# A change to a kernel

A Trainium2 kernel in raw Bass. Each change is traced through the code before it is run; then its result is given, and at the end why.

## The inputs

From the reference program:

~~~python
D_MODEL = 1024
BATCH = 1
SEQ = 256
DEPTH = 4
N_MIXERS = 3
SB_HEADS = 16
SB_HEAD_DIM = D_MODEL // SB_HEADS
SB_BLOCK = 128
SSD_EXPAND = 2
SSD_D_INNER = SSD_EXPAND * D_MODEL
SSD_HEAD_DIM = 64
SSD_HEADS = SSD_D_INNER // SSD_HEAD_DIM
SSD_GROUPS = 8
SSD_HPG = SSD_HEADS // SSD_GROUPS
SSD_STATE = 128
SSD_CONV = 4
SSD_CHUNK = 128
SSD_CONV_DIM = SSD_D_INNER + 2 * SSD_GROUPS * SSD_STATE
SSD_IN_DIM = SSD_D_INNER + SSD_CONV_DIM + SSD_HEADS
SSD_NORM_GROUP = SSD_D_INNER // SSD_GROUPS
SC_WIDTH = 3
D_FF = 2816
RMS_EPS = 1e-6
N_SB_LAYERS = (DEPTH + 2) // 3
N_SSD_LAYERS = (DEPTH + 1) // 3
N_SC_LAYERS = DEPTH // 3
kernel_name = "hybrid_sb_ssd_shortconv_macaron"
_drawn_inputs = setup_inputs
def setup_inputs(seed: int = 0) -> dict:
    key = jax.random.key(seed)
    ks = jax.random.split(key, 24)
    f32 = jnp.float32
    def wn(k, shape, fan_in):
        return jax.random.normal(k, shape, f32) * (fan_in ** -0.5)
    def gain(k, shape):
        return 1.0 + 0.01 * jax.random.normal(k, shape, f32)
    dt0 = jnp.exp(jax.random.uniform(ks[14], (N_SSD_LAYERS, SSD_HEADS), f32)
                  * (np.log(0.1) - np.log(0.001)) + np.log(0.001))
    dt_bias = dt0 + jnp.log(-jnp.expm1(-dt0))
    return {
        "x": jax.random.normal(ks[0], (BATCH, SEQ, D_MODEL), f32),
        "ffn1_norm": gain(ks[1], (DEPTH, D_MODEL)),
        "ffn1_w_gu": wn(ks[2], (DEPTH, D_MODEL, 2 * D_FF), D_MODEL),
        "ffn1_w_down": wn(ks[3], (DEPTH, D_FF, D_MODEL), D_FF),
        "mix_norm": gain(ks[4], (DEPTH, D_MODEL)),
        "ffn2_norm": gain(ks[5], (DEPTH, D_MODEL)),
        "ffn2_w_gu": wn(ks[6], (DEPTH, D_MODEL, 2 * D_FF), D_MODEL),
        "ffn2_w_down": wn(ks[7], (DEPTH, D_FF, D_MODEL), D_FF),
        "sb_w_qkv": wn(ks[8], (N_SB_LAYERS, D_MODEL, 3 * D_MODEL), D_MODEL),
        "sb_w_o": wn(ks[9], (N_SB_LAYERS, D_MODEL, D_MODEL), D_MODEL),
        "ssd_w_in": wn(ks[10], (N_SSD_LAYERS, D_MODEL, SSD_IN_DIM), D_MODEL),
        "ssd_conv_w": wn(ks[11], (N_SSD_LAYERS, SSD_CONV, SSD_CONV_DIM), SSD_CONV),
        "ssd_conv_b": 0.01 * jax.random.normal(ks[12], (N_SSD_LAYERS, SSD_CONV_DIM), f32),
        "ssd_dt_bias": dt_bias,
        "ssd_a_log": jnp.log(jax.random.uniform(ks[15], (N_SSD_LAYERS, SSD_HEADS), f32, 1.0, 16.0)),
        "ssd_d": gain(ks[16], (N_SSD_LAYERS, SSD_HEADS)),
        "ssd_norm": gain(ks[17], (N_SSD_LAYERS, SSD_D_INNER)),
        "ssd_w_out": wn(ks[18], (N_SSD_LAYERS, SSD_D_INNER, D_MODEL), SSD_D_INNER),
        "sc_w_in": wn(ks[19], (N_SC_LAYERS, D_MODEL, 3 * D_MODEL), D_MODEL),
        "sc_conv_w": wn(ks[20], (N_SC_LAYERS, SC_WIDTH, D_MODEL), SC_WIDTH),
        "sc_w_out": wn(ks[21], (N_SC_LAYERS, D_MODEL, D_MODEL), D_MODEL),
        "final_norm": gain(ks[22], (D_MODEL,)),
    }
def setup_inputs(seed=0):
    import zlib
    import numpy as np
    out = dict(_drawn_inputs(seed))
    spreads = {}
    factors = {'ffn1_norm': 5.483,
     'mix_norm': 2.973,
     'ffn2_norm': 7.427,
     'ssd_conv_b': 26.811,
     'ssd_d': 64.0,
     'ssd_norm': 56.256,
     'final_norm': 31.819}
    for name, (base, spread) in spreads.items():
        noise = np.random.default_rng([zlib.crc32(name.encode()), seed]).standard_normal(out[name].shape)
        drawn = base * np.exp(spread * noise) if base else spread * noise
        out[name] = __import__('jax').numpy.asarray(drawn.astype(out[name].dtype))
    for name, factor in factors.items():
        out[name] = (out[name] * factor).astype(out[name].dtype)
    return out
~~~

## The kernel

This version passes the check below. Parts that the changes do not touch are left out, as marked.

~~~python
from contextlib import ExitStack
import concourse.bass as bass
from concourse import mybir
F32 = mybir.dt.float32
F32R = mybir.dt.float32r
ACT = mybir.ActivationFunctionType
ALU = mybir.AluOpType
P = 128
SEQ, D, DFF = 256, 1024, 2816
HALVES = SEQ // P
KD = D // P
NB = D // 512
QUARTERS = NB * HALVES
EPS = 1e-6
HEADS, HEAD_DIM = 16, 64
# ... lines 16 to 28 left out
def unit_col(u):
    return sum(256 if kind == "H" else 512 for kind in UNITS[:u])
def down_parts(u):
    return 1 if UNITS[u] == "H" else 2
def ffn_order():
    order, turned, waiting = [], {}, []
    for u, kind in enumerate(UNITS):
        own = {"P": ("G0", "G1", "U0", "U1"), "H": ("H0", "H1"),
               "S": ("B11", "A1", "B22", "A3", "B21", "A2", "A4")}[kind]
        own = [(u, name) for name in own]
        lead, head = {"P": (1, 2), "H": (1, 2), "S": (2, 3)}[kind]
# ... lines 40 to 45 left out
        if kind == "S" and UNITS[u - 1] == "H":
# ... lines 47 to 54 left out
    return order + waiting + [(u, f"D{j}") for j in range(down_parts(u))], turned
FFN_ORDER, TURNED_AFTER = ffn_order()
N_UNITS, N_SUMS = len(UNITS), UNITS.count("S")
HOME = {"A1": "B11", "A2": "B11", "A3": "B12", "A4": "B21"}
# ... lines 59 to 66 stand in the diff
          ("ffn", 3, 0), ("attention", 3, 1), ("ffn", 3, 1)]
BLOCKS = {"ffn": len(FFN_ORDER), "attention": 4 + 8 + 4, "ssd": 1 + 8 + 16 + 8, "conv": 16 + 4}
def build_trunk(nc, x, ffn1_norm, ffn1_w_gu, ffn1_w_down, mix_norm, ffn2_norm, ffn2_w_gu,
                ffn2_w_down, sb_w_qkv, sb_w_o, ssd_w_in, ssd_conv_w, ssd_conv_b, ssd_dt_bias,
                ssd_a_log, ssd_d, ssd_norm, ssd_w_out, sc_w_in, sc_conv_w, sc_w_out, final_norm,
                out):
    base, total = [], 0
    for kind, _, _ in PHASES:
        base.append(total)
        total += BLOCKS[kind]
    base.append(total)
# ... lines 78 to 83 left out
        return before(p, attention=1, ssd=1, conv=1)
    def raw_base(p):
        return before(p, ssd=3 * SSD_G, conv=2 * KD)
    def chan_base(p):
        return before(p, ssd=4 * SSD_G, conv=KD)
    def tap_base(p):
        return before(p, ssd=3 * 4 * SSD_G, conv=SC_W * KD)
# ... lines 91 to 93 left out
        return before(p, conv=KD)
    def mt_base(p):
        return before(p, attention=KD, ssd=SSD_G, conv=KD)
    def mtp_base(p):
        return before(p, attention=KD, ssd=SSD_G)
# ... lines 99 to 141 left out
    def block_columns(n):
        p = max(q for q in range(n_phases) if base[q] <= n)
        kind, i = PHASES[p][0], n - base[p]
# ... lines 145 to 154 left out
    def place(p, i, name, n_dmas):
        n = base[p] + i
# ... lines 157 to 160 left out
        if name in LAST_USE:
            last_op = base[p] + FFN_ORDER.index((FFN_ORDER[i][0], LAST_USE[name]))
# ... lines 163 to 166 left out
    for p, (kind, _, index) in enumerate(PHASES):
        for i in range(BLOCKS[kind]):
            n = base[p] + i
# ... lines 170 to 186 left out
    with ctx:
        ctx.enter_context(nc.allow_non_contiguous_dma(reason="parameter rows"))
        def sb(name, shape, dt=F32):
            return ctx.enter_context(nc.sbuf_tensor(name, shape, dt))
        def sem(name):
            return ctx.enter_context(nc.semaphore(name))
# ... lines 193 to 201 left out
        N_REST = SSD_INNER // P + SSD_CONV_DIM // P + SC_W * KD
        par = sb("par", [P, N_NORM + N_TAP + N_REST])
        ident = sb("ident", [P, P])
        ones = sb("ones", [P, P])
# ... lines 206 to 212 stand in the diff
        rstd = sb("rstd", [P, 2])
        half_rstd = sb("half_rstd", [P, 2])
        rstd_diag = sb("rstd_diag", [P, HALVES, P])
        rstd_row = sb("rstd_row", [P, SEQ])
# ... lines 217 to 244 left out
        z_soft = area(2 * 384).rearrange("p (b c) -> p b c", b=2)
        softplus = area(2 * 384).rearrange("p (b c) -> p b c", b=2)
        att = area(2 * 384).rearrange("p (b c) -> p b c", b=2)
# ... lines 248 to 268 left out
        dt_bias_bc = sb("dt_bias_bc", [P, SSD_HEADS])
        a_log_bc = sb("a_log_bc", [P, SSD_HEADS])
        d_bc = sb("d_bc", [P, SSD_HEADS])
        dts = sb("dts", [P, 9, CH])
# ... lines 273 to 278 stand in the diff
        dta_lo = sb("dta_lo", [P, CH], F32R)
        upper_r = sb("upper_r", [P, P], F32R)
        acum_t = sb("acum_t", [CH, P])
# ... lines 282 to 286 left out
        bank = [ctx.enter_context(nc.psum_tensor(f"bank{i}", [P, 512], F32)) for i in range(8)]
        up = bank[4:6]
        tb = bank[6:8]
        z_bank = bank[4:7]
# ... lines 291 to 304 left out
        const_zero = sem("const_zero")
        const_done = sem("const_done")
# ... lines 307 to 345 left out
        dt_copied, dt_turned = sem("dt_copied"), sem("dt_turned")
        xd_done = sem("xd_done")
        z_silu = sem("z_silu")
# ... lines 349 to 355 stand in the diff
        dt_act, dt_dve = sem("dt_act"), sem("dt_dve")
        cum2_ps, seg_done, decay_done = sem("cum2_ps"), sem("seg_done"), sem("decay_done")
        acum_t_done, seg_out = sem("acum_t_done"), sem("seg_out")
# ... lines 359 to 372 left out
        def acc_wait(eng, p, i):
            kind = PHASES[p][0]
            if i == 3:
                eng.wait_ge(block_used, base[p + 1])
            elif kind == "ffn":
                eng.wait_ge(acc_ready, before(p, ffn=3, attention=2, ssd=2, conv=2) + i + 1)
            elif i == 1:
                eng.wait_ge(block_used, base[p + 1] - 1)
# ... lines 381 to 402 left out
        def _(sp):
# ... lines 404 to 415 left out
            def load(m):
                p, i, name, _, slot, freed = loads[m]
                kind, layer, index = PHASES[p]
                if freed is not None:
                    sp.wait_ge(lo_done, freed + 1)
                    if slot >= SSD_STAGE_SLOTS and freed < base[after_ssd - 1] <= base[p]:
# ... lines 422 to 453 left out
            sp.dma_start(final_gain, final_norm.rearrange("(a d) -> a d", a=1).to_broadcast([P, D])).then_inc(gain_in, 16)
# ... lines 455 to 461 left out
        def _(pool):
            pool.memset(ident[:, :], 0.0).then_inc(const_zero, 1)
            pool.wait_ge(const_zero, 1)
            pool.affine_select(out=ident[:, :], in_=ident[:, :], compare_op=ALU.not_equal, fill=1.0,
                               base=0, pattern=[[-1, P]], channel_multiplier=1).then_inc(const_done, 1)
            pool.memset(neg_half[:, :], -0.5).then_inc(const_zero, 1)
            pool.memset(ones[:, :], 1.0).then_inc(const_zero, 1)
# ... lines 469 to 483 stand in the diff
            pool.dma_start(a_log_bc[:, :], ssd_a_log.to_broadcast([P, SSD_HEADS])).then_inc(bc_in, 16)
            pool.dma_start(d_bc[:, :], ssd_d.to_broadcast([P, SSD_HEADS])).then_inc(bc_in, 16)
            def root(mean, t, result, step_sem, first, done, scale):
                pool.tensor_scalar(t[:, 2:4], mean, scale, EPS, ALU.mult, ALU.add).then_inc(step_sem, 1)
                pool.wait_ge(step_sem, first)
                pool.tensor_tensor(result, t[:, 2:4], neg_half[:, :], ALU.pow).then_inc(done, 1)
            def phase_rstd(p):
                pool.wait_ge(sq_done, QUARTERS * (p + 1))
                pool.tensor_tensor(ms[:, 0:2], ss[:, 0:2], ss[:, 2:4], ALU.add).then_inc(rms_step, 1)
# ... lines 493 to 497 left out
                if PHASES[p][0] == "ffn":
                    pool.tensor_scalar(half_rstd[:, :], rstd[:, :], 0.5, None, ALU.mult).then_inc(half_done, 1)
# ... lines 500 to 502 left out
                for h in range(HALVES):
                    pool.tensor_scalar(rstd_diag[:, h, :], ident[:, :], rstd[:, h:h + 1], None,
                                       ALU.mult).then_inc(diag_done, 1)
# ... lines 506 to 513 left out
            def weight_sums(p):
                _, layer, index = PHASES[p]
                w_gu = (ffn1_w_gu, ffn2_w_gu)[index][layer]
                for u in range(N_UNITS):
# ... lines 518 to 522 left out
                    pool.dma_start(stage[other][:, :].rearrange("p (k c) -> p k c", k=4), b22,
                                   accum_op=ALU.add).then_inc(a3_in, 16)
                    pool.wait_ge(lo_done, base[p] + FFN_ORDER.index((u, "A1")) + 1)
                    pool.dma_start(stage[to][:, :].rearrange("p (k c) -> p k c", k=4), b22,
                                   accum_op=ALU.add).then_inc(a2_in, 16)
            for p in range(n_phases + 1):
# ... lines 529 to 531 left out
                if p < n_phases and PHASES[p][0] == "ssd":
# ... lines 533 to 539 left out
                    for q in range(4):
                        if q >= 1:
                            pool.wait_ge(block_used, base[p] + 4 + q)
                        rows_ = seg_rows[16 * q:16 * (q + 1), :].rearrange("(a h) l -> a (h l)", a=1)
                        pool.dma_start(decay[:, q // 2, 4 * (q % 2):4 * (q % 2 + 1), :, :].rearrange("p g r l -> p (g r l)"),
                                       rows_.to_broadcast([P, 16 * P])).then_inc(seg_in[q], 16)
                    for g in range(SSD_G):
# ... lines 547 to 550 left out
                        for c in range(2):
                            d = decay[:, c, g, :, :]
                            pool.tensor_tensor(d, d, cb[:, c:c + 1, :].to_broadcast([P, SSD_HPG, P]),
                                               ALU.mult).then_inc(wdec_done, 1)
                    y_root(SSD_G - 1)
        @block.scalar
        def _(act):
            def split(n):
                if n >= total:
                    return
                s, q, c = slot_of[n], n % SPLIT_SLOTS, block_columns(n)
                p = max(r for r in range(n_phases) if base[r] <= n)
                u, name = FFN_ORDER[n - base[p]] if PHASES[p][0] == "ffn" else (0, None)
                sums = sums_before(nth("ffn", p), u)
                if name in SUM_STEP:
                    act.wait_ge(w_summed, len(SUM_STEP) * sums + SUM_STEP[name])
                elif name == "A2":
                    act.wait_ge(a2_in, 16 * (sums + 1))
                elif name == "A3":
                    act.wait_ge(a3_in, 16 * (sums + 1))
                else:
                    act.wait_ge(stage_in[s], loaded[n])
                if n >= SPLIT_SLOTS:
                    act.wait_ge(block_used, n - SPLIT_SLOTS + 1)
                act.activation(w_hi[q][:, 0:c], stage[s][:, 0:c], ACT.Copy).then_inc(hi_done, 1)
# ... lines 576 to 611 left out
            def ffn(p):
                f, b0 = nth("ffn", p), base[p]
# ... lines 614 to 639 left out
                def released(u, name, i):
                    if name == "G1":
                        silu(u, i, 512, lambda h: bank[4 + h][:, :])
                    elif name == "H1":
                        silu(u, i, 256, lambda h: bank[4 + h][:, 0:256])
                    elif name == "B11":
                        part(p1, bank[4], i)
                    elif name == "A1":
                        part(p5, bank[5], i)
                    elif name == "A2":
# ... lines 650 to 653 left out
                def released_by_sums(u, name):
# ... lines 655 to 657 left out
                    elif name == "A4" and u == N_UNITS - 1:
# ... lines 659 to 670 left out
            def attention(p):
                a = nth("attention", p)
                b0 = base[p]
# ... lines 674 to 690 left out
                def attend(h):
                    act.wait_ge(log_att_done, HEADS * a + h + 1)
                    act.activation(att[:, h % 2, :], att[:, h % 2, :], ACT.Exp).then_inc(att_done, 1)
# ... lines 694 to 697 left out
                for j in range(4):
                    split(b0 + 8 + 2 * j)
                    for m in range(HEADS_PER_J):
                        h = HEADS_PER_J * j + m
                        H = HEADS * a + h
                        if h >= 5 and h % 2:
                            o_hi((h - 5) // 2)
                        act.wait_ge(z_ps, H + 1)
                        act.activation(z_soft[:, h % 2, :], z_bank[h % 3][:, 0:384], ACT.Abs).then_inc(abs_done, 1)
                        act.wait_ge(abs_done, H + 1)
                        act.activation(z_soft[:, h % 2, :], z_soft[:, h % 2, :], ACT.Exp, scale=-1.0).then_inc(exp_done, 1)
                        act.wait_ge(exp_done, H + 1)
# ... lines 710 to 722 stand in the diff
            def ssd(p):
                b0 = base[p]
                split(b0 + 2)
                rstd_row_copy(p)
# ... lines 727 to 838 left out
            def conv_mixer(p):
                b0 = base[p]
# ... lines 841 to 867 left out
        def _(dve):
            def split(n):
                if n >= total:
                    return
                s, q, c = slot_of[n], n % SPLIT_SLOTS, block_columns(n)
                dve.wait_ge(hi_done, n + 1)
                dve.tensor_tensor(w_lo[q][:, 0:c], stage[s][:, 0:c], w_hi[q][:, 0:c].bitcast(F32),
                                  ALU.subtract).then_inc(lo_done, 1)
            def by_column(columns, rest):
                return columns.unsqueeze(2).to_broadcast([P, columns.shape[1], rest])
            def update(p, i):
# ... lines 879 to 884 left out
                dve.scalar_tensor_tensor(xq, acc(i)[:, :], half_rstd[:, h:h + 1] if kind == "ffn" else 1.0, xq,
                                         ALU.mult, ALU.add).then_inc(x_updated, 1)
            def entry(p):
# ... lines 888 to 891 left out
                def gain(i):
                    n = i // 2
                    dve.wait_ge(xt_ps, QUARTERS * p + i + 1)
                    dve.tensor_tensor(xg[:, i, :].rearrange("p (k t) -> p k t", k=4),
                                      tb[i % 2][:, :].rearrange("p (k t) -> p k t", k=4),
                                      by_column(par[:, gains(p) + 4 * n:gains(p) + 4 * (n + 1)], P),
                                      ALU.mult).then_inc(xg_done, 1)
# ... lines 899 to 903 left out
                if kind is not None:
# ... lines 905 to 915 left out
                    split(base[p] + 1)
# ... lines 917 to 924 left out
                for h in range(HALVES):
                    for n in range(NB):
                        cols = slice(512 * n, 512 * (n + 1))
                        dve.scalar_tensor_tensor(xn[:, h, cols], x_res[:, h, cols], rstd[:, h:h + 1],
                                                 final_gain[:, cols], ALU.mult, ALU.mult).then_inc(xn_done, 1)
            def ffn(p):
                f, b0 = nth("ffn", p), base[p]
                def hidden(u, i, cols, source):
                    for h in range(HALVES):
                        dve.wait_ge(silu_done, 2 * (N_UNITS * f + u) + h + 1)
                        dve.wait_ge(block_used, b0 + i + 1)
                        dve.tensor_tensor(hid[:, h, 0:cols], source(h), sg[:, h, 0:cols], ALU.mult).then_inc(gated, 1)
                def hidden_summed(u, h):
                    dve.wait_ge(silu_done, 2 * (N_UNITS * f + u) + h + 1)
                    dve.wait_ge(part_summed, 5 * sums_before(f, u) + (2, 5)[h])
                    dve.tensor_tensor(hid[:, h, :], hid[:, h, :], sg[:, h, :], ALU.mult).then_inc(gated, 1)
# ... lines 941 to 949 left out
                def weight_sum(u, name):
# ... lines 951 to 955 left out
                    elif name == "A3":
                        dve.wait_ge(stage_in[home[p, u, "B22"][0]], home[p, u, "B22"][1])
                        to, a, b = w("B12"), w("B22"), w("B12")
                    elif name == "A2":
# ... lines 960 to 966 left out
                    dve.tensor_tensor(to, a, b, ALU.add).then_inc(w_summed, 1)
                def x_sums():
                    for i, (a, b, op) in enumerate(((xg[:, 1, :], xg[:, 3, :], ALU.subtract),
                                                    (x_sum[:, 0, :], xg[:, 0, :], ALU.subtract),
                                                    (xg[:, 0, :], xg[:, 1, :], ALU.subtract),
                                                    (xg[:, 2, :], x_sum[:, 1, :], ALU.add))):
# ... lines 973 to 981 left out
                def released(u, name, i):
                    if name == "U1":
                        hidden(u, i, 512, lambda h: bank[6 + h][:, :])
                    elif name == "H1":
                        hidden(u, i, 256, lambda h: bank[4 + h][:, 256:512])
                    elif name == "A3":
                        dve.wait_ge(block_used, b0 + i + 1)
                        part_sum(u, p57, p5, bank[6][:, :], 2, ALU.subtract)
                    elif name == "B21":
                        dve.wait_ge(block_used, b0 + i + 1)
                        part_sum(u, hid[:, 0, :], bank[7][:, :], p1, 1, ALU.add)
                    elif name == "A2":
# ... lines 994 to 996 left out
                    elif name == "A4":
                        dve.wait_ge(block_used, b0 + i + 1)
                        part_sum(u, hid[:, 1, :], bank[6][:, :], p16, 3, ALU.add)
# ... lines 1000 to 1008 left out
                for i in range(len(FFN_ORDER)):
# ... lines 1010 to 1015 left out
                    if i + 2 < len(FFN_ORDER):
# ... lines 1017 to 1019 left out
                        elif name == "A3" and not BY_DMA:
                            weight_sum(u, "A2")
                        elif name == "B21":
# ... lines 1023 to 1025 left out
            def attention(p):
                a, b0 = nth("attention", p), base[p]
                for i in range(2, 8):
                    split(b0 + i)
                def qk_scale(j, c):
                    if c < 2:
                        dve.wait_ge(qk_ps, 3 * (4 * a + j) + 2)
                    else:
                        dve.wait_ge(block_used, b0 + 4 + 2 * j + 2)
                    qk = bank[c // 2][:, SEQ * (c % 2):SEQ * (c % 2 + 1)]
                    if c < 2:
                        dve.scalar_tensor_tensor(q_t[:, j % 2, c, :], qk, HEAD_DIM ** -0.5,
                                                 rstd_row[:, :], ALU.mult, ALU.mult).then_inc(qk_done, 1)
                        return
                    if j == 0:
                        dve.wait_ge(padded, 3 * a + 1)
                    for e in range(2):
                        r = slice(HEAD_DIM * e, HEAD_DIM * (e + 1))
                        mm = dve.tensor_tensor(k_t[r, j % 2, c % 2, e, :], qk[r, :], rstd_row[r, :], ALU.mult)
# ... lines 1045 to 1056 stand in the diff
                                      mt_hi[:, pair, :].bitcast(F32), ALU.subtract).then_inc(mt_lo_done, 1)
                dve.wait_ge(row_done, rows_before(p) + 1)
# ... lines 1059 to 1093 stand in the diff
            def ssd(p):
                b0 = base[p]
                split(b0 + 2)
                row = lambda k: dts[:, k, :]
                both = lambda v: v.unsqueeze(1).to_broadcast([P, 2, SSD_HEADS])
                pair = lambda v: v.rearrange("p (c h) -> p c h", c=2)
                dve.wait_ge(row_done, rows_before(p) + 1)
                for i in range(QUARTERS):
                    h = i % 2
                    x4 = xg[:, i, :].rearrange("p (k t) -> p k t", k=4)
                    dve.tensor_tensor(x4, x4, rstd_row[:, h * P:(h + 1) * P].unsqueeze(1).to_broadcast([P, 4, P]),
                                      ALU.mult).then_inc(xs_scaled, 1)
# ... lines 1106 to 1111 left out
                for h in range(HALVES):
                    cols = slice(SSD_HEADS * h, SSD_HEADS * (h + 1))
                    mm = dve.scalar_tensor_tensor(row(0)[:, cols], bank[1][:, cols], rstd[:, h:h + 1], dt_bias_bc[:, :],
                                                  ALU.mult, ALU.add)
                mm.then_inc(dt_dve, 1)
                dve.wait_ge(dt_act, 3)
                chain(dt_dve, 2, dve.tensor_scalar(row(4), row(2), 1.0, None, ALU.add))
# ... lines 1119 to 1121 left out
                chain(dt_dve, 6, dve.tensor_tensor(row(5), row(1), row(2), ALU.mult))
                chain(dt_dve, 7, dve.scalar_tensor_tensor(row(4), row(0), 0.0, row(3), ALU.max, ALU.add))
                chain(dt_dve, 8, dve.tensor_tensor(row(6), row(4), row(5), ALU.add))
                dve.wait_ge(dt_act, 4)
                dve.scalar_tensor_tensor(pair(row(0)), pair(row(6)), -1.0, both(dts[:, 8, 0:SSD_HEADS]),
                                         ALU.mult, ALU.mult).then_inc(dt_dve, 1)
                chain(dta_split, 1, dve.tensor_scalar(upper_r[:, :], upper[:, :], 1.0, None, ALU.mult))
                dve.wait_ge(dt_dve, 9)
                chain(dta_split, 2, dve.tensor_scalar(dta_hi[:, :], row(0), 1.0, None, ALU.mult))
# ... lines 1131 to 1153 left out
                def taps(g, c0):
                    for i in range(1, SSD_CONV):
                        for c in (c0, c0 + 1):
# ... lines 1157 to 1161 left out
                            dve.scalar_tensor_tensor(chan[:, c, i:SEQ], bank[c][:, 0:SEQ - i], par[:, t:t + 1],
                                                     chan[:, c, i:SEQ], ALU.mult, ALU.add).then_inc(tap_done, 1)
                def heads(v):
                    return v.rearrange("p (r d) -> p r d", r=SSD_HPG)
                def y_rows(g):
# ... lines 1167 to 1169 left out
                    dve.tensor_tensor(y_sb[:, 0, :], up[0][:, 0:256], xd[:, 0, :], ALU.add).then_inc(y_step, 1)
                    dve.tensor_tensor(heads(y_sb[:, 1, :]), heads(up[1][:, 256:512]),
                                      by_column(e_off[:, h0:h0 + SSD_HPG], SSD_P), ALU.mult).then_inc(y_step, 1)
                    chain(y_step, 5 * g + 3, dve.tensor_tensor(xd[:, 1, :], up[0][:, 256:512], xd[:, 1, :], ALU.add))
                    chain(y_step, 5 * g + 4, dve.tensor_tensor(y_sb[:, 1, :], y_sb[:, 1, :], xd[:, 1, :], ALU.add))
                    dve.wait_ge(z_silu, g + 1)
                    dve.tensor_tensor(y_sb[:, :, :], y_sb[:, :, :], z_sb[:, :, 256 * g:256 * (g + 1)],
                                      ALU.mult).then_inc(y_step, 1)
                def y_lo(g):
                    dve.wait_ge(mt_hi_done, mt_base(p) + g + 1)
                    for c in range(2):
                        k = YNORM + 2 * g + c
                        last = dve.scalar_tensor_tensor(mt_lo[:, 2 * g + c, :], up[0][:, c * SEQ:(c + 1) * SEQ],
                                                        par[:, k:k + 1], mt_hi[:, 2 * g + c, :].bitcast(F32),
                                                        ALU.mult, ALU.subtract)
# ... lines 1185 to 1187 left out
                for g in range(SSD_G):
# ... lines 1189 to 1194 left out
                    for h in range(HALVES):
                        col = SSD_HEADS * h + h0
                        dve.tensor_tensor(heads(xdt[:, h, :]), heads(tb[0][:, 256 * h:256 * (h + 1)]),
                                          by_column(dts[:, 6, col:col + SSD_HPG], SSD_P),
                                          ALU.mult).then_inc(xdt_done, 1)
                    dve.wait_ge(tok_act, g + 1)
                    dve.wait_ge(tok_ps, 2 * g + 2)
                    dve.tensor_tensor(cb[:, :, :], tb[1][:, 0:256].rearrange("p (c l) -> p c l", c=2),
                                      upper[:, :].unsqueeze(1).to_broadcast([P, 2, P]), ALU.mult).then_inc(tok_dve, 1)
                    dve.wait_ge(xdt_done, 2 * g + 1)
                    dve.wait_ge(dt_act, 7)
                    dve.tensor_tensor(heads(x_end), heads(xdt[:, 0, :]),
                                      by_column(to_end[:, h0:h0 + SSD_HPG], SSD_P), ALU.mult).then_inc(tok_dve, 1)
# ... lines 1208 to 1212 left out
                    dve.tensor_tensor(xd.rearrange("p h (r d) -> p h r d", r=SSD_HPG),
                                      tb[0][:, :].rearrange("p (h r d) -> p h r d", h=2, r=SSD_HPG),
                                      d_bc[:, h0:h0 + SSD_HPG].unsqueeze(1).unsqueeze(3)
                                      .to_broadcast([P, 2, SSD_HPG, SSD_P]), ALU.mult).then_inc(xd_done, 1)
# ... lines 1217 to 1222 left out
            def conv_mixer(p):
                b0 = base[p]
# ... lines 1225 to 1229 left out
                for j in range(KD):
# ... lines 1231 to 1233 left out
                    if j == 0:
                        dve.wait_ge(row_done, rows_before(p) + 1)
                        chain(squared_done, 1, dve.tensor_tensor(rstd_squared, rstd_row[:, :], rstd_row[:, :], ALU.mult))
                    dve.tensor_tensor(c_sb[:, b, :], bank[5 * b][:, 0:SEQ], rstd_squared, ALU.mult).then_inc(chan_done, 1)
                    dve.wait_ge(raw_ps, raw_base(p) + 2 * j + 2)
                    dve.wait_ge(chan_done, chan_base(p) + j + 1)
                    dve.tensor_tensor(ch[:, b, :], bank[5 * b + 1][:, 0:SEQ], c_sb[:, b, :], ALU.mult).then_inc(tap_done, 1)
# ... lines 1241 to 1243 left out
                    for i in range(1, SC_W):
                        t = SCTAPS + (SC_W - 1 - i) * KD + j
                        dve.scalar_tensor_tensor(u_sb[:, b, i:SEQ], ch[:, b, 0:SEQ - i], par[:, t:t + 1],
                                                 u_sb[:, b, i:SEQ], ALU.mult, ALU.add).then_inc(tap_done, 1)
                        dve.wait_ge(tap_done, tap_base(p) + 3 * j + i + 1)
                    dve.tensor_tensor(u_sb[:, b, :], u_sb[:, b, :], rstd_row[:, :], ALU.mult).then_inc(u_normed, 1)
                    dve.wait_ge(u_normed, nth("conv", p) * KD + j + 1)
                    dve.wait_ge(block_used, b0 + 2 * j + 2)
                    dve.tensor_tensor(bu[:, b, :], bank[5 * b + 2][:, 0:SEQ], u_sb[:, b, :], ALU.mult).then_inc(mt_src, 1)
                    if j < KD - 1:
                        split(b0 + 4 + 2 * j)
                bu_lo(KD - 1)
                for i in range(18, 21):
                    split(b0 + i)
            dve.wait_ge(par_sb, 1)
# ... lines 1259 to 1267 stand in the diff
        def _(pe):
            PASSES = ((0, 0), (0, 1), (1, 0))
            def parts_of(first):
                return (PASSES[:2], PASSES[2:]) if first else (PASSES,)
# ... lines 1272 to 1275 left out
            def w_stationary(out_, x_, w, passes, start, stop):
                for a, b in passes:
                    mm = pe.matmul(out_, w[b], x_[a], start=start and (a, b) == (0, 0), stop=stop and (a, b) == (1, 0),
                                   skip_group_check=True)
# ... lines 1280 to 1287 left out
            def transpose_entry(p, i):
# ... lines 1289 to 1297 left out
                for k in range(4):
                    xk = x_res[:, h, 512 * n + k * P:512 * n + (k + 1) * P]
                    mm = pe.transpose(tb[i % 2][:, k * P:(k + 1) * P], xk, ident[:, :])
# ... lines 1301 to 1306 left out
                    for i in range(QUARTERS - 1):
                        transpose_entry(p, i)
            def entry_last(p):
                transpose_entry(p, QUARTERS - 1)
            def rstd_to_row(p):
                if rows_before(p) == 0:
                    pe.wait_ge(const_done, 5)
                pe.wait_ge(diag_done, 2 * rows_before(p) + 2)
                pe.wait_ge(xg_done, QUARTERS * (p + 1))
                for h in range(HALVES):
                    mm = pe.matmul(tb[1][:, h * P:(h + 1) * P], ones[:, :], rstd_diag[:, h, :], start=True, stop=True)
                mm.then_inc(row_ps, 1)
            def ffn(p):
                f, b0 = nth("ffn", p), base[p]
                def gate_banks_free(u):
# ... lines 1322 to 1325 left out
                    elif UNITS[u - 1] == "H":
# ... lines 1327 to 1357 left out
                def product(n, out_, x_, start, stop):
                    for k in range(4):
                        x, w = x_(k), w_pair(n, 512 * k, 512)
                        for a, b in PASSES:
                            mm = pe.matmul(out_[:, :], x[a], w[b], start=start and k == 0 and (a, b) == (0, 0),
                                           stop=stop and k == 3 and (a, b) == (1, 0), skip_group_check=True)
# ... lines 1364 to 1385 left out
                def hidden_transpose(u):
                    pe.wait_ge(gated, 2 * (N_UNITS * f + u + 1))
                    for b in range(down_parts(u)):
                        for c in range(2):
                            for h in range(HALVES):
                                col = P * (2 * b + c)
                                mm = pe.transpose(tb[b][:, c * SEQ + h * P:c * SEQ + (h + 1) * P],
                                                  hid[:, h, col:col + P], ident[:, :])
                        mm.then_inc(ht_ps, 1)
                for i, (u, name) in enumerate(FFN_ORDER):
# ... lines 1396 to 1402 left out
                    elif name in ("G0", "G1", "H0", "H1"):
# ... lines 1404 to 1406 left out
                    elif name in ("U0", "U1"):
# ... lines 1408 to 1410 left out
                    elif name == "B11":
                        gate_banks_free(u)
                        product(n, bank[4], x_part(0, 0), True, True)
                    elif name == "A1":
                        pe.wait_ge(xs_lo_done, 4 * (f + 1))
                        product(n, bank[5], x_sum_part(0), True, True)
                    elif name == "B22":
                        pe.wait_ge(part_copied, 3 * sums_before(f, u) + 2)
                        product(n, bank[5], x_sum_part(3), False, True)
                    elif name == "A3":
                        up_banks_free(u)
                        product(n, bank[6], x_sum_part(2), True, True)
                    elif name == "B21":
                        product(n, bank[7], x_part(0, 1), True, True)
                    elif name == "A2":
                        product(n, bank[4], x_sum_part(1), False, True)
                    elif name == "A4":
# ... lines 1428 to 1434 left out
            def out_part(p, kq, nb, h, ks=range(4)):
                kind = PHASES[p][0]
                first, nk = out_blocks(kind)
                n, i = base[p] + first + NB * kq + nb, 2 * nb + h
# ... lines 1439 to 1442 left out
                elif h == 0 and ks[0] == 0:
# ... lines 1444 to 1452 left out
                elif kq == nk - 1:
# ... lines 1454 to 1467 left out
            def attention(p):
                a, b0 = nth("attention", p), base[p]
# ... lines 1470 to 1501 left out
                def scores(h):
                    j, m = divmod(h, HEADS_PER_J)
                    H = HEADS * a + h
                    pe.wait_ge(qk_done, 4 * (4 * a + j + 1))
                    if h >= 3:
                        pe.wait_ge(log_att_done, H - 2)
                    elif h == 0:
                        pe.wait_ge(v_done, 4 * a + 2)
                    elif h == 2:
# ... lines 1511 to 1526 stand in the diff
                                  skip_group_check=True)
                    for part in (sp_hi, sp_lo):
                        mm = pe.matmul(z[:, P:SEQ], neg_ones_r[:, :], part[:, h % 3, SEQ:SEQ + P], start=False, stop=True,
                                       skip_group_check=True)
                    mm.then_inc(cum_ps, 1)
                def values(h):
                    j, m = divmod(h, HEADS_PER_J)
                    pe.wait_ge(att_done, HEADS * a + h + 1)
# ... lines 1535 to 1539 left out
                    w = att[:, h % 2, :]
                    v = lambda kb: v_sb[:, kb, P * h:P * (h + 1)]
                    o = o_bank(pair)[:, 0:SEQ]
                    pe.matmul(o[:, 0:SEQ], v(0), w[:, 0:SEQ], start=h % 2 == 0, stop=True, skip_group_check=True)
                    mm = pe.matmul(o[:, P:SEQ], v(1), w[:, SEQ:SEQ + P], start=False, stop=True, skip_group_check=True)
                    if h % 2:
                        mm.then_inc(mt_ps, 1)
                def fill(parts):
                    for e in parts:
# ... lines 1549 to 1551 left out
                        elif kq == 0 and i == 3:
# ... lines 1553 to 1556 left out
                for h in range(HEADS):
# ... lines 1558 to 1561 left out
                    else:
                        fill(FILLERS[m])
# ... lines 1564 to 1568 left out
                fill(LAST_FILLERS[0])
                cumulate(HEADS - 2)
                values(HEADS - 3)
                fill(LAST_FILLERS[1])
                cumulate(HEADS - 1)
                values(HEADS - 2)
                fill(LAST_FILLERS[2])
                values(HEADS - 1)
                fill(LAST_FILLERS[3])
                for i in range(QUARTERS):
                    out_part(p, 1, i // 2, i % 2, range(2, 4))
            def ssd(p):
                b0 = base[p]
# ... lines 1582 to 1592 left out
                def dt_turn():
                    pe.wait_ge(dt_copied, 1)
                    for h in range(HALVES):
                        mm = pe.transpose(bank[1][:, SSD_HEADS * h:SSD_HEADS * (h + 1)], dt_chan[:, h * P:(h + 1) * P],
                                          ident[0:SSD_HEADS, 0:SSD_HEADS])
# ... lines 1598 to 1608 left out
                for nb in range(4):
                    for kh in range(2):
# ... lines 1611 to 1614 left out
                        for passes in parts_of(n == b0):
                            for h in range(HALVES):
                                if n == b0 and PASSES[0] in passes:
                                    pe.wait_ge(xt_hi_done, QUARTERS * p + h + 1)
                                elif n == b0:
# ... lines 1620 to 1648 left out
                def x_to_tokens(g):
# ... lines 1650 to 1654 left out
                    for h in range(HALVES):
                        for c in range(2):
                            mm = pe.transpose(tb[0][:, 256 * h + P * c:256 * h + P * (c + 1)],
                                              chan[:, c, h * P:(h + 1) * P], ident[:, :])
                    mm.then_inc(tok_ps, 1)
                def scores(g):
# ... lines 1661 to 1664 left out
                    pe.transpose(tb[1][:, 256:384], chan[:, 2, 0:P], ident[:, :]).then_inc(tok_ps, 1)
# ... lines 1666 to 1685 left out
                def y_transpose(g):
                    pe.wait_ge(y_done, 2 * (g + 1))
                    for c in range(2):
                        for h in range(HALVES):
                            mm = pe.transpose(up[0][:, c * SEQ + h * P:c * SEQ + (h + 1) * P],
                                              y_sb[:, h, c * P:(c + 1) * P], ident[:, :])
# ... lines 1692 to 1694 left out
                for g in range(SSD_G):
                    def stream(slices):
                        for s in slices:
                            if g + 1 < SSD_G:
                                xbc_slice(g + 1, s)
                            elif s % 2 == 0:
# ... lines 1701 to 1754 left out
            pe.wait_ge(const_done, 1)
# ... lines 1756 to 1778 left out
~~~

## The check

Each version is built for the chip and then run in the instruction-level simulator with its race detector on. The run must end, and the outputs must be finite and agree with the reference within bounds. A version can fail by a data race, a semaphore race, a deadlock, NaN or inf, wrong values, a read of memory that it has not written, or a refusal by the build. The simulator fills memory that was never written with NaN and refuses most reads of bytes that still belong to an earlier tile. The race detector takes semaphore waits and drains, with what follows from them, as order. Queue order serves between TensorE's matmuls and transposes, except in the row-tile case below; on another engine it does not order a compute instruction's write after an earlier compute instruction's read, whatever the distance. It also counts as data races, when nothing orders them, two engines on one PSUM bank and 32-partition quadrant, reads included; two matmuls from different row tiles of one tiling mode into one bank and quadrant; and two Pool instructions in which different Q7 cores both read or both write the same 16 partitions, the cores being counted from each operand's start partition. A wait on an engine's compute instruction covers its earlier compute instructions. Most reads of SBUF or PSUM bytes last written under another tensor's name are refused, padding included.

## Change 1, to the kernel above

~~~diff
--- before.py
+++ after.py
@@ -59,8 +59,8 @@
 LAST_USE = {"B11": "A2", "B12": "A3", "B22": "B22", "B21": "A4"}
 BY_DMA = 1
 SUM_STEP = {"A1": 1, "A4": 2}
-FILLERS = ((0, 1), (2,), (3,), (4,))
-LAST_FILLERS = ((5, 6), (7, 8), (9, 10), (11,))
+FILLERS = ((0, 1), (2, 3), (4,), (5,))
+LAST_FILLERS = ((6, 7), (8, 9), (10,), (11,))
 PHASES = [("ffn", 0, 0), ("attention", 0, 0), ("ffn", 0, 1),
           ("ffn", 1, 0), ("ssd", 1, 0), ("ffn", 1, 1),
           ("ffn", 2, 0), ("conv", 2, 0), ("ffn", 2, 1),
@@ -206,7 +206,6 @@
         upper = sb("upper", [P, P])
         neg_lower = sb("neg_lower", [P, P])
         neg_ones = sb("neg_ones", [P, P])
-        keep = sb("keep", [P, P])
         bar = sb("bar", [P, P])
         ss = sb("ss", [P, QUARTERS])
         ms = sb("ms", [P, 4])
@@ -273,6 +272,8 @@
         acum = sb("acum", [P, CH])
         neg_lower_r = sb("neg_lower_r", [P, P], F32R)
         neg_ones_r = sb("neg_ones_r", [P, P], F32R)
+        ident_r = sb("ident_r", [P, P], F32R)
+        bar_r = sb("bar_r", [P, P], F32R)
         sp_hi, sp_lo = (m[:, KD:KD + 5, :].rearrange("p k t -> p (k t)")[:, 0:3 * 384].rearrange("p (b c) -> p b c", b=3)
                         for m in (mt_hi, mt_lo))
         dta_hi = sb("dta_hi", [P, CH], F32R)
@@ -349,7 +350,7 @@
         v_ps, v_done = sem("v_ps"), sem("v_done")
         qk_ps, qk_done = sem("qk_ps"), sem("qk_done")
         z_ps, abs_done, exp_done, ln_done = sem("z_ps"), sem("abs_done"), sem("exp_done"), sem("ln_done")
-        sp_step, sp_masked, sp_hi_done, sp_done = sem("sp_step"), sem("sp_masked"), sem("sp_hi_done"), sem("sp_done")
+        sp_ready, sp_hi_done, sp_done = sem("sp_ready"), sem("sp_hi_done"), sem("sp_done")
         const_rounded = sem("const_rounded")
         padded = sem("padded")
         cum_ps, log_att_done, att_done = sem("cum_ps"), sem("log_att_done"), sem("att_done")
@@ -469,15 +470,12 @@
             pool.memset(upper[:, :], 1.0).then_inc(const_zero, 1)
             pool.memset(neg_lower[:, :], -1.0).then_inc(const_zero, 1)
             pool.memset(neg_ones[:, :], -1.0).then_inc(const_zero, 1)
-            pool.memset(keep[:, :], 1.0).then_inc(const_zero, 1)
             pool.memset(bar[:, :], 0.0).then_inc(const_zero, 1)
-            pool.wait_ge(const_zero, 8)
+            pool.wait_ge(const_zero, 7)
             pool.affine_select(out=upper[:, :], in_=upper[:, :], compare_op=ALU.is_ge, fill=0.0,
                                base=0, pattern=[[1, P]], channel_multiplier=-1).then_inc(const_done, 1)
             pool.affine_select(out=neg_lower[:, :], in_=neg_lower[:, :], compare_op=ALU.is_ge, fill=0.0,
                                base=0, pattern=[[-1, P]], channel_multiplier=1).then_inc(const_done, 1)
-            pool.affine_select(out=keep[:, :], in_=keep[:, :], compare_op=ALU.is_gt, fill=0.0,
-                               base=0, pattern=[[1, P]], channel_multiplier=-1).then_inc(const_done, 1)
             pool.affine_select(out=bar[:, :], in_=bar[:, :], compare_op=ALU.is_gt, fill=-1e30,
                                base=0, pattern=[[1, P]], channel_multiplier=-1).then_inc(const_done, 1)
             pool.dma_start(dt_bias_bc[:, :], ssd_dt_bias.to_broadcast([P, SSD_HEADS])).then_inc(bc_in, 16)
@@ -710,13 +708,13 @@
                         act.activation(z_soft[:, h % 2, :], z_soft[:, h % 2, :], ACT.Ln, bias=1.0).then_inc(ln_done, 1)
                         if h >= 2:
                             attend(h - 2)
-                        act.wait_ge(sp_masked, H + 1)
+                        act.wait_ge(sp_ready, H + 1)
                         act.activation(sp_hi[:, h % 3, :], softplus[:, h % 2, :], ACT.Copy).then_inc(sp_hi_done, 1)
-                        if m == (1 if j < 3 else 3):
+                        if m == 1:
                             split(b0 + 9 + 2 * j)
+                split(b0 + 16)
                 attend(HEADS - 2)
                 o_hi(6)
-                split(b0 + 16)
                 attend(HEADS - 1)
                 o_hi(7)
                 split(b0 + 17)
@@ -1045,12 +1043,8 @@
                     mm.then_inc(qk_done, 1)
                 def weigh(h):
                     dve.wait_ge(cum_ps, HEADS * a + h + 1)
-                    e = att[:, h % 2, :].rearrange("p (b c) -> p b c", b=3)
-                    z = z_bank[h % 3][:, 0:384].rearrange("p (b c) -> p b c", b=3)
-                    dve.scalar_tensor_tensor(e[:, 0:3:2, :], z[:, 0:3:2, :], 0.0,
-                                             bar[:, :].unsqueeze(1).to_broadcast([P, 2, P]), ALU.min, ALU.add)\
-                       .then_inc(sp_step, 1)
-                    dve.tensor_scalar(e[:, 1, :], z[:, 1, :], 0.0, None, ALU.min).then_inc(log_att_done, 1)
+                    dve.tensor_scalar(att[:, h % 2, :], z_bank[h % 3][:, 0:384], 0.0, None,
+                                      ALU.min).then_inc(log_att_done, 1)
                 def o_lo(pair):
                     dve.wait_ge(mt_hi_done, mt_base(p) + pair + 1)
                     dve.tensor_tensor(mt_lo[:, pair, :], o_bank(pair)[:, 0:SEQ],
@@ -1059,35 +1053,32 @@
                 for c in range(4):
                     qk_scale(0, c)
                 for j in range(4):
-                    split(b0 + 8 + 2 * j)
                     for m in range(HEADS_PER_J):
                         h = HEADS_PER_J * j + m
                         H = HEADS * a + h
+                        if h >= 2:
+                            weigh(h - 2)
                         if h >= 5 and h % 2:
                             o_lo((h - 5) // 2)
-                        if j < 3 and m >= 2:
-                            qk_scale(j + 1, 2 * m - 4)
-                            qk_scale(j + 1, 2 * m - 3)
-                        if h >= 2:
-                            weigh(h - 2)
+                        if m in (0, 2):
+                            split(b0 + 8 + 2 * j + m // 2)
+                        elif m == 3 and j < 3:
+                            qk_scale(j + 1, 2)
+                            qk_scale(j + 1, 3)
                         dve.wait_ge(ln_done, H + 1)
                         dve.scalar_tensor_tensor(softplus[:, h % 2, :], z_bank[h % 3][:, 0:384], 0.0,
-                                                 z_soft[:, h % 2, :], ALU.max, ALU.add).then_inc(sp_step, 1)
-                        dve.wait_ge(sp_step, HEADS * 2 * a + h + 1 + max(0, h - 1))
-                        diag = softplus[:, h % 2, :].rearrange("p (b c) -> p b c", b=3)[:, 0:3:2, :]
-                        dve.tensor_tensor(diag, diag, keep[:, :].unsqueeze(1).to_broadcast([P, 2, P]),
-                                          ALU.mult).then_inc(sp_masked, 1)
+                                                 z_soft[:, h % 2, :], ALU.max, ALU.add).then_inc(sp_ready, 1)
                         dve.wait_ge(sp_hi_done, H + 1)
                         dve.tensor_tensor(sp_lo[:, h % 3, :], softplus[:, h % 2, :], sp_hi[:, h % 3, :].bitcast(F32),
                                           ALU.subtract).then_inc(sp_done, 1)
                         if m == 2 and j < 3:
-                            split(b0 + 9 + 2 * j)
+                            qk_scale(j + 1, 0)
+                            qk_scale(j + 1, 1)
                 weigh(HEADS - 2)
-                split(b0 + 15)
                 o_lo(6)
                 weigh(HEADS - 1)
+                o_lo(7)
                 split(b0 + 16)
-                o_lo(7)
             def chain(semaphore, value, instruction):
                 instruction.then_inc(semaphore, 1)
                 dve.wait_ge(semaphore, value)
@@ -1259,9 +1250,11 @@
             for p, (kind, _, _) in enumerate(PHASES):
                 entry(p)
                 if p == 0:
-                    dve.wait_ge(const_done, 5)
+                    dve.wait_ge(const_done, 4)
                     dve.tensor_copy(neg_lower_r[:, :], neg_lower[:, :]).then_inc(const_rounded, 1)
                     dve.tensor_copy(neg_ones_r[:, :], neg_ones[:, :]).then_inc(const_rounded, 1)
+                    dve.tensor_copy(ident_r[:, :], ident[:, :]).then_inc(const_rounded, 1)
+                    dve.tensor_copy(bar_r[:, :], bar[:, :]).then_inc(const_rounded, 1)
                 {"ffn": ffn, "attention": attention, "ssd": ssd, "conv": conv_mixer}[kind](p)
             entry(n_phases)
         @block.tensor
@@ -1511,16 +1504,18 @@
                         pe.wait_ge(v_done, 4 * a + 3)
                     if h == 0:
                         pe.wait_ge(padded, 3 * (a + 1))
+                        pe.wait_ge(const_rounded, 4)
                     kk, qq = k_t[:, j % 2, m // 2, m % 2, :], q_t[:, j % 2, m // 2, :]
                     z = z_bank[h % 3]
                     pe.matmul(z[:, 0:SEQ], kk[:, 0:P], qq, start=True, stop=True, skip_group_check=True)
                     pe.matmul(z[:, SEQ:SEQ + P], kk[:, P:SEQ], qq[:, P:SEQ], start=False, stop=True,
+                              skip_group_check=True)
+                    pe.matmul(z[:, 0:SEQ + P].rearrange("p (b c) -> p b c", b=3)[:, 0:3:2, :], ident_r[:, :],
+                              bar_r[:, :].unsqueeze(1).to_broadcast([P, 2, P]), start=False, stop=True,
                               skip_group_check=True).then_inc(z_ps, 1)
                 def cumulate(h):
                     H = HEADS * a + h
                     pe.wait_ge(sp_done, H + 1)
-                    if H == 0:
-                        pe.wait_ge(const_rounded, 2)
                     z = z_bank[h % 3]
                     for part in (sp_hi, sp_lo):
                         pe.matmul(z[:, 0:SEQ + P], neg_lower_r[:, :], part[:, h % 3, :], start=False, stop=True,
~~~

### Trace

1. Hunks in order.
   - `FILLERS` and `LAST_FILLERS`: the twelve filler parts are regrouped, from (2,1,1,1) and (2,2,2,1) to (2,2,1,1) and (2,2,1,1).
   - `keep` is removed. `ident_r` and `bar_r` are added, both F32R [128,128].
   - Semaphores `sp_step` and `sp_masked` are removed and `sp_ready` is added.
   - Pool set-up: the `keep` memset and its `affine_select` go, and the `const_zero` wait drops from 8 to 7.
   - ACT attention: waits on `sp_ready`, splits the odd block at m == 1 for every j, and moves `split(b0 + 16)` ahead of `attend(HEADS - 2)`.
   - DVE `weigh`: one `tensor_scalar` min over 384 columns.
   - DVE head loop: `weigh`, `o_lo`, `split` and `qk_scale` are reordered, the mask multiply is gone, and the tail is reordered.
   - DVE set-up: the `const_done` wait drops from 5 to 4, with two more rounded copies.
   - PE `scores`: waits `const_rounded` 4 and adds a third matmul into blocks 0 and 2 of `z`. `cumulate` loses its `const_rounded` wait.

2. Filler parts. Old and new tuples both cover 0 to 11 once each. The body of `fill` is mostly left out (lines 1549 to 1556), so its match with `qk_ps` and `block_used` cannot be traced fully.

3. Space. One 512-byte row goes and two come, so growth is 512 bytes per partition. That is small.

4. `const_zero`. Increments before the wait: `ident` 1, `neg_half` 2, `ones` 3, `upper` 4, `neg_lower` 5, `neg_ones` 6, `bar` 7. The old list had `keep` as 7 and `bar` as 8, matching the old constant 8. The new wait of 7 is met and covers all memsets.

5. `const_done`. Old increments on Pool: `ident` 1, `upper` 2, `neg_lower` 3, `keep` 4, `bar` 5. The old DVE line `dve.wait_ge(const_done, 5)` agrees with this total. New increments: `ident` 1, `upper` 2, `neg_lower` 3, `bar` 4. The DVE wait was changed to 4 and is met, so `ident`, `neg_lower` and `bar` are final before the four copies. `neg_ones` was covered by the `const_zero` wait in front of the selects.

6. Which other waits use `const_done`? Printed on PE: `pe.wait_ge(const_done, 1)` at the start, which is met by `ident`. Also in `rstd_to_row`, outside the diff: `if rows_before(p) == 0:` followed by `pe.wait_ge(const_done, 5)`. Five is now one more than the printed increments. Could another engine add the fifth? The old total of five was formed by the Pool selects alone, and the Pool set-up from the first memset to the last select is wholly printed. No printed line elsewhere increments `const_done`, and the author's own DVE constant moved from 5 to 4 with the removed select. The semaphore stays at 4.

7. Is that wait reached? `rows_before(p)` returns `before(p, attention=1, ssd=1, conv=1)`. The phases start with ffn (p = 0) and attention (p = 1), so at p = 1 it counts no earlier row phase and is 0. The `rstd_to_row` call site is in left-out lines, but the only printed increment of `row_ps` is in it. The row it makes is what `rstd_row_copy` and DVE's `dve.wait_ge(row_done, rows_before(p) + 1)` rely on. In attention DVE takes that wait with value 1 before `qk_scale(0, c)`. So PE must enter `rstd_to_row` at p = 1 with the condition true, and it waits for `const_done` >= 5 with the value at 4.

8. Follow the block. PE issues nothing after that wait, so `row_ps` stays 0. ACT cannot copy the row, `row_done` stays below 1, and DVE cannot get past its wait. `qk_done` does not rise, no scores are made, and later blocks are never used. Pool has finished its constants and has no further select. Nothing releases PE.

9. The new matmul. `ident_r` as stationary and `bar_r` broadcast to [128,2,128] give 256 output columns in one bank, inside the 512 limit. The first matmul has start=True over columns 0 to 255. The second, with start=False, finds cleared bits at 256 to 383 and overwrites. The third then finds bits set in blocks 0 and 2 and adds, as the Trainium skill's PSUM page states. The `z_ps` increment moved to this last matmul, so ACT does not read the bank while PE writes it. `const_rounded` reaches 4 from DVE's four copies, which orders the reads of both new tensors.

10. Values. Where column <= partition, `bar` is -1e30. Then Abs gives about 1e30, Exp of its negative gives 0, Ln(1 + 0) gives 0, and max(z, 0) + 0 gives 0. That is the result the `keep` multiply used to give. `cumulate` adds finite sums to -1e30, the min keeps it, and Exp gives 0. Products of 0 with -1e30 are finite zeros, so no NaN arises.

11. `sp_ready`. There is one increment per head and ACT waits H + 1. DVE's own later read of `softplus` follows `sp_hi_done` H + 1, which ACT raises only after `sp_ready`, so the read after write is ordered. ACT's `Abs` at head h + 2 rewrites `z_soft[h % 2]` after ACT passed `sp_ready` for h, which closes the write after read. No printed wait on `sp_step` or `sp_masked` remains.

12. `weigh`. DVE writes `att[h % 2]` after `cum_ps` H + 1. The printed tail has `cumulate(HEADS - 1)` after `values(HEADS - 3)`, so the earlier reader of that slot is covered by this wait. `log_att_done` now sits on the only instruction of `weigh`, which reads all three blocks.

13. Splits. DVE splits at m = 0 and m = 2: j = 0 gives b0+8 and b0+9, j = 1 gives b0+10 and b0+11, j = 3 gives b0+14 and b0+15, then b0+16 in the tail. None is skipped or doubled. ACT's odd block at m == 1 comes before DVE's at m == 2. Whether `block_used` rises early enough for all of these depends on the left-out filler lines, but those are reached only after step 7's wait.

14. Forecast. The mask by matmul, the values and the new semaphore hold up. The certain fault, on every schedule, is PE waiting for `const_done` 5 in the first `rstd_to_row` when only four increments remain. It comes at the first attention phase, before any head is scored, and nothing else printed fails earlier. The run is expected to stop in a deadlock.

Verdict before the run: it deadlocks (chance of passing: 3 in 100).

### Result

The version deadlocked.

~~~text
DeadlockException: Deadlock detected!
simulate(): machine quiescent with 15 timeline(s) still parked — deadlock:
  Core 0: PE is stuck at I-8187 (EventSemaphore, just before kernel.py:1310): const_done (Sem117) is 4 and must be >= 5. Everything found on this core that adds to it has run; PL I-966 (TensorScalarAffineSelect, kernel.py:479) is the last in program order.
  Core 0: PL is stuck at I-1009 (TensorTensor, k
~~~

## Trying a fix

Step 6 of the trace already found this fault. The message's I-8187, just before line 1310, is the wait in `rstd_to_row`: `const_done` is 4 and must be >= 5, and I-966 at line 479, the `bar` select, is Pool's last increment. The Pool line I-1009 is cut off.

~~~diff
--- before.py
+++ after.py
@@ -1304,5 +1304,5 @@
             def rstd_to_row(p):
                 if rows_before(p) == 0:
-                    pe.wait_ge(const_done, 5)
+                    pe.wait_ge(const_done, 4)
                 pe.wait_ge(diag_done, 2 * rows_before(p) + 2)
                 pe.wait_ge(xg_done, QUARTERS * (p + 1))
~~~

The count of 4 is exactly what the four selects give, so PE passes into the row matmuls, and the `ones` memset stays covered by Pool's wait for `const_zero` 7 ahead of the counted selects. The new risk is what the deadlock hid: the regrouped fillers against the moved splits, whose waits are partly left out, and the precision of scores once -1e30 passes through float32r. Those parts look consistent where printed. Chance of passing: 77 in 100.

The patched version passed the check.

The run confirms that PE gets past its wait and that the regrouped fillers and splits hold in the simulator; a chip was not tried. The patch cures the fault and gives up nothing. Two readings need narrowing: I-966 is the last increment of `const_done`, not "Pool's last increment", and the wait for `const_zero` 7 is not "ahead of the counted selects": the `ident` select precedes it, the other three follow.

## Why change 1 failed

A `wait_ge` for more than all increments together can never pass; the rule comes from the code and the message. Before the change the `keep` select supplied one of the five increments, the fourth in program order, so the wait of 5 matched the total. The hang page of the Trainium skill names an unsatisfiable semaphore wait as a usual cause of kernel hangs, so a chip would be harmed too. The chip itself was not run.

The trace in hindsight. The forecast was right. Steps 5 and 6 decided it: four increments counted, then the unchanged wait of 5 found outside the diff. Step 7 placed the wait in the first row phase, although the call site is left out; the message confirms that PE reaches it. The pass of the patched version settles, for the checker, the doubts left open in steps 2 and 13 about filler parts and splits, and it agrees with steps 9 to 12 on the mask matmul, its values, `sp_ready` and `weigh`. Step 12 rested partly on the printed tail alone, since lines of the PE head loop are left out.

To carry over. When a change removes an instruction that increments a shared counting semaphore, recount the total and compare it with every wait on that semaphore on every engine, including waits in functions that the diff does not touch.
